# A change to a kernel

A Trainium2 kernel in raw Bass. Each change is traced through the code before it is run; then its result is given, and at the end why.

## The inputs

From the reference program:

~~~python
D_MODEL = 1024
BATCH = 1
SEQ = 256
DEPTH = 2
N_MIXERS = 2
MLA_HEADS = 8
MLA_Q_RANK = 384
MLA_KV_RANK = 256
MLA_NOPE_DIM = 128
MLA_ROPE_DIM = 64
MLA_V_DIM = 128
ROPE_THETA = 10000.0
MOBA_HEADS = 8
MOBA_HEAD_DIM = D_MODEL // MOBA_HEADS
MOBA_BLOCK = 256
MOBA_TOP_K = 3
REL_BUCKETS = 32
REL_MAX_DISTANCE = 1024
D_FF = 4 * D_MODEL
Q_BLOCK = 128
RMS_EPS = 1e-6
N_MLA_LAYERS = (DEPTH + 1) // 2
N_MOBA_LAYERS = DEPTH // 2
DEPTH_2 = 1
GRID_W = 64
CTX_LEN = 256
EPS = 1e-6
NA_HEADS = 8
HEAD_DIM = 64
NA_WIDTH = NA_HEADS * HEAD_DIM
NA_ROWS = 8
NA_COLS = 16
SSD_HEADS = 8
SSD_HEAD_DIM = 64
SSD_WIDTH = SSD_HEADS * SSD_HEAD_DIM
SSD_GROUPS = 2
SSD_STATE = 128
SSD_CONV = 3
SSD_CHUNK = 128
GN = SSD_GROUPS * SSD_STATE
XBC_WIDTH = SSD_WIDTH + 2 * GN
MIX_WIDTH = NA_WIDTH + SSD_WIDTH
IN_WIDTH = 3 * NA_WIDTH + SSD_WIDTH + XBC_WIDTH + 2 * SSD_HEADS
D_FF_2 = 2816
FFN_CONV = 3
_drawn_inputs = setup_inputs
def setup_inputs(seed=0):
    out = dict(first_inputs(seed))
    for name, value in second_inputs(seed + 1).items():
        if name != "x":
            out[name + "_2"] = value
    return out
def setup_inputs(seed=0):
    import zlib
    import numpy as np
    out = dict(_drawn_inputs(seed))
    spreads = {}
    factors = {'mla_q_a_norm': 5.154,
     'mla_kv_a_norm': 3.461,
     'mla_q_nope_norm': 5.835,
     'mla_q_rope_norm': 8.0,
     'mla_k_nope_norm': 7.248,
     'mla_k_rope_norm': 8.0,
     'moba_q_norm': 8.0,
     'moba_k_norm': 8.0,
     'ctx_2': 5.284,
     'ada_b_2': 4.563,
     'norm1_w_2': 3.671,
     'rpb_2': 8.0,
     'ssd_conv_b_2': 57.518,
     'a_log_2': 3.469,
     'ssd_d_2': 64.0,
     'ssd_norm_w_2': 5.502,
     'norm2_w_2': 3.37,
     'ffn_conv_b_2': 35.345}
    for name, (base, spread) in spreads.items():
        noise = np.random.default_rng([zlib.crc32(name.encode()), seed]).standard_normal(out[name].shape)
        drawn = base * np.exp(spread * noise) if base else spread * noise
        out[name] = __import__('jax').numpy.asarray(drawn.astype(out[name].dtype))
    for name, factor in factors.items():
        out[name] = (out[name] * factor).astype(out[name].dtype)
    return out
~~~

## The kernel

This version passes the check below. Parts that the changes do not touch are left out, as marked.

~~~python
import math
from contextlib import ExitStack
import numpy as np
import concourse.bass as bass
from concourse import mybir
F32 = mybir.dt.float32
F32R = mybir.dt.float32r
I32 = mybir.dt.int32
ALU = mybir.AluOpType
ACT = mybir.ActivationFunctionType
AX = mybir.AxisListType
P = 128
T = 256
D = 1024
KD = D // P
# ... lines 16 to 23 left out
KF2 = FF2 // P
# ... lines 25 to 27 left out
COLS = dict(attn_norm=16, mlp_norm=16, c_norm=5, q_nope=1, k_nope=1, moba_q=1, moba_k=1, norm1=8, norm2=8,
            ada_cols=32, conv_w=24, conv_b=8, fconv_w=3 * KF2, fconv_b=KF2, ssd_norm=4, c=8, c_ctx=8)
ROWS = dict(q_rope=ROPE, k_rope=ROPE, dt_bias=16, a_log=16, ssd_d=8)
CONSTS = dict(ident=128, upto=256, since=256, after=128, before=128, ones=128, causal=384, grid=128, inv_freq=32)
# ... lines 32 to 45 left out
def alternate(steps):
    seq = [(0, 0), (0, 1), (1, 0)]
    for s in range(1, steps):
        seq += [(0, s + 1)] if s + 1 < steps else []
        seq.append((1, s))
    return seq
# ... lines 52 to 58 stand in the diff
    small, at = {}, 0
    for name, n in SMALL:
        small[name] = at
        at += n
    chunk, unit, down = 0, 0, 0
    first_chunk, first_unit, released = {}, {}, []
    for name, n, units, group in GEMMS:
        first_chunk[name], first_unit[name] = chunk, unit
        if name in MLPS:
            for is_down, step in alternate(n // 2):
                if not is_down:
                    released.append(("gemm", unit + up_step(name, step) + 1))
# ... lines 71 to 73 left out
                else:
                    released.append(("small", small[MLPS[name]] + 4))
        else:
            per = units * group // n
            for j in range(n):
                if (j + 1) % group:
                    down += 1
                    released.append(("down", down))
                else:
                    released.append(("gemm", unit + per * (j // group + 1)))
        chunk += n
        unit += units
# ... lines 86 to 91 stand in the diff
        if name == "z":
            first_unit["na_o"], first_unit["y"] = unit, unit + 2
            unit += 6
# ... lines 95 to 101 stand in the diff
HID0 = dict(mlp0=0, mlp1=16, glu=32)
RAW = ("m0", "h1", "m1")
HC_ORDER = (2, 3, 0, 1)
def causal_order():
    seq = [("S", 0), ("S", 1), ("S", 2)]
    for h in range(H):
# ... lines 108 to 140 left out
def program(nc, weights, x_in, ctx_in, cols_in, rows_in, consts_in, pos_col_in, t5_pos_in, t5_cols_in, rpb_in, gates_dram,
            final_dram, t5_dram, out):
    with ExitStack() as stack:
        def sbuf(name, shape, dt=F32):
            return stack.enter_context(nc.sbuf_tensor(name, shape, dt))
        def sem(name):
            return stack.enter_context(nc.semaphore(name))
# ... lines 148 to 153 left out
        gates = sbuf("gates", [P, 2, D])
# ... lines 155 to 158 left out
        stat = sbuf("stat", [P, 384])
# ... lines 160 to 186 left out
        xn = view(work, 4096, 2, D)
        part = view(arena, 4096, 16, 512)
        ident = const("ident")
# ... lines 190 to 226 left out
        final = arena[:, 8192:8192 + D]
        raw_down = view(arena, 4096, 2, D)
# ... lines 229 to 238 left out
        def act_pair(which, k, a, n):
            return tuple(acts[:, which, p, k * T + a:k * T + a + n] for p in range(2))
        x_in_sb = sem("x_loaded")
        ctx_in_sb = sem("ctx_loaded")
        params_in, consts_in_sb = sem("params_loaded"), sem("consts_loaded")
        zeros_ready = sem("zero_rows_ready")
        rpb_loaded = sem("rpb_loaded")
        w_loaded = [sem(f"w_loaded{i}") for i in range(2)]
        hi_ready, lo_ready = sem("w_hi_ready"), sem("w_lo_ready")
# ... lines 248 to 253 stand in the diff
        t5_pos_sb, t5_inds, t5_evicted = sem("t5_params_loaded"), sem("t5_indicators"), sem("t5_evicted")
        t5_stored = [sem(f"t5_rows_stored{i}") for i in range(2)]
        t5_bias_in = sem("t5_bias_loaded")
        gemm_free = [sem(f"gemm_free{i}") for i in range(4)]
        small_ready = sem("small_ready")
        small_free = [sem(f"small_free{i}") for i in range(4)]
# ... lines 260 to 262 left out
        x_added, x_sq = sem("gated_product_added"), sem("x_squares_summed")
# ... lines 264 to 270 left out
        means_ready, roots_ready = sem("means_ready"), sem("roots_ready")
# ... lines 272 to 277 left out
        out_ready, stored = sem("out_ready"), sem("stored")
        def gbank(u):
            return ps[u % 4]
        def sbank(u):
            return ps[4 + u % 4]
        def gemm_out(eng, u, i=None):
            eng.wait_ge(gemm_ready, u + 1 if i is None else 4 * i + (u + 1))
        def gemm_gone(eng, u):
            eng.wait_ge(gemm_free[u % 4], u // 4 + 1)
        def small_out(eng, u):
            eng.wait_ge(small_ready, u + 1)
        def small_gone(eng, u):
            eng.wait_ge(small_free[u % 4], u // 4 + 1)
# ... lines 291 to 293 left out
            def step(self, ins):
                ins.then_inc(self.sem, 1)
                self.n += 1
            def settle(self):
                self.eng.wait_ge(self.sem, self.n + self.turn)
# ... lines 299 to 309 left out
        def released(eng, c, i=None, per=0):
            kind, value = RELEASED[c]
            semaphore = {"gemm": gemm_ready, "down": down_used, "small": small_ready}[kind]
            eng.wait_ge(semaphore, value if i is None else per * i + value)
# ... lines 314 to 325 left out
        def value_of(name, n, a=0, m=2):
            at = (0 if name == "hx" else 2048) + 512 * n + T * a
            return att[:, at:at + T * m]
# ... lines 329 to 332 left out
        def _(sp):
            sp.dma_start(x[:, :, :], x_in).then_inc(x_in_sb, 16)
            def load(name, j, i=None, pitch=0):
                c = GC[name] + j
                w, at = weights[name], j
                if c >= 2:
                    sp.wait_ge(lo_ready, c - 1 if i is None else pitch * i + (c - 1))
                src = w[at] if i is None else w[pitch * i + at]
                sp.dma_start(raw[:, c % 2, 0:w.shape[2]], src).then_inc(w_loaded[c % 2], 16)
# ... lines 342 to 356 left out
            sp.dma_start(gates[:, :, :].rearrange("p a b -> p (a b)"), gates_dram).then_inc(gates_in, 16)
# ... lines 358 to 362 left out
            sp.wait_ge(gemm_ready, GU["mlp1"])
            sp.dma_start(ctx, ctx_in).then_inc(ctx_in_sb, 16)
            load_mlp("mlp1", 3, 3)
            sp.wait_ge(ada_used, 24)
            sp.dma_start(bias[:, :], rpb_in).then_inc(rpb_loaded, 16)
# ... lines 368 to 375 left out
            sp.wait_ge(gemm_ready, GU["out"])
            sp.dma_start(final, final_dram).then_inc(final_in, 16)
            def load_down(step, i=None):
                if i is not None or step >= 2:
                    sp.wait_ge(down_lo, step - 1 if i is None else 4 * i + (step - 1))
                w = weights["glu_down"]
                sp.dma_start(raw_down[:, step % 2, :], w[step] if i is None else w[4 * i + step])\
                    .then_inc(down_loaded[step % 2], 16)
            sp.wait_ge(normed, 5)
# ... lines 385 to 388 left out
            with sp.Fori(0, 4) as i:
                for step in range(2, 6):
                    load_down(step, i)
                    load("glu", step + 2, i, 4)
            load_down(18)
            load("glu", 20)
            load_down(19)
            load("glu", 21)
# ... lines 397 to 403 stand in the diff
        def _(pool):
            pool.memset(half[:, :], -0.5).then_inc(pool_step, 1)
            pool.wait_ge(pool_step, 1)
            def roots(first, last):
                for n in range(first, last):
                    a, b = ROOTS[n]
                    pool.wait_ge(means_ready, n + 1)
                    pool.tensor_tensor(stat[:, a:b], stat[:, a:b], half[:, 0:b - a], ALU.pow).then_inc(roots_ready, 1)
# ... lines 412 to 414 left out
            roots(0, 5)
# ... lines 416 to 418 left out
            roots(5, 6)
            for n in range(8):
# ... lines 421 to 426 left out
                for m, (dst, a, b) in enumerate(sums):
                    if m > 1:
                        pool.wait_ge(pool_step, CTX0 + 7 * (n // 2) + 3 * (n % 2) + m)
                    pool.tensor_tensor(dst, a, b, ALU.add).then_inc(pool_step, 1)
# ... lines 431 to 433 left out
            roots(6, 8)
            pool.wait_ge(small_ready, SU["att1"] + 24)
            for j in (12, 13):
                ada_load(j, bias)
            roots(8, 10)
# ... lines 439 to 441 left out
            roots(10, 11)
# ... lines 443 to 446 left out
            small_out(pool, SU["cb"] + 1)
            pool.memset(nqT[1][0:64], 0.0).then_inc(zeros_ready, 1)
            pool.wait_ge(zeros_ready, 3)
            roots(11, len(ROOTS))
        @block.tensor
        def _(pe):
            def small_start(u):
                if u >= 4:
                    pe.wait_ge(small_free[u % 4], u // 4)
            def gemm_start(u, i=None):
                if u >= 4:
                    pe.wait_ge(gemm_free[u % 4], u // 4 if i is None else i + u // 4)
            def weights_in(c, i=None, pitch=0):
                pe.wait_ge(lo_ready, c + 1 if i is None else pitch * i + (c + 1))
# ... lines 461 to 466 left out
            def flip(u, pieces, large=False):
                (gemm_start if large else small_start)(u)
                for at, src in pieces:
                    k, m = src.shape[0], src.shape[1]
                    ins = pe.transpose((gbank if large else sbank)(u)[0:m, at:at + k], src, ident[0:k, 0:k])
                ins.then_inc(gemm_ready if large else small_ready, 1)
            def rows_to_cols(name):
                for t in range(2):
                    pe.wait_ge(normed, t + 1)
# ... lines 476 to 487 stand in the diff
                flip(SU[name] + n, [(P * f, x[:, t, (4 * half + f) * P:(4 * half + f + 1) * P]) for f in range(4)])
            def rows_units(c, u, kts, width, piece, lhs, group=1, i=None, pitch=0, between=None):
                pieces = range(0, width, piece)
                for g in range(group):
                    weights_in(c + g, i, pitch)
                    w = slot(c + g, kts, width)
                    for m, a in enumerate(pieces):
                        for t in range(len(lhs)):
# ... lines 496 to 498 left out
                            for k in range(kts):
                                ins = product(gbank(n)[:, 0:piece], lhs[t](kts * g + k),
# ... lines 501 to 519 left out
            def rows_of(which, kts=0):
                return [lambda k, t=t: act_pair(which, kts + k, t * P, P) for t in range(2)]
            def cols_unit(c, u, feats, which, i=None, pitch=0, start_=True):
                w = slot(c, KD, 256)
                gemm_start(u, i)
                for n, (f, wh) in enumerate(zip(feats, which)):
# ... lines 526 to 539 left out
            def mlp(name, norm, steps, tiles, turns, after=None, then=None):
                c0, u0, d0 = GC[name], GU[name], SU[MLPS[name]]
# ... lines 542 to 548 left out
                def down(n, s, i=None):
                    weights_in(c0 + n, i, 8)
                    pe.wait_ge(act_lo, LO0[name] + s + 1 if i is None else 4 * i + (LO0[name] + s + 1))
                    w = slot(c0 + n, tiles, D)
                    for half_ in range(2):
                        for t in range(2):
# ... lines 555 to 560 left out
                            if i is None and s == steps - 1:
                                ins.then_inc(small_ready, 1)
# ... lines 563 to 581 left out
            def t5_products(b):
                pe.wait_ge(t5_inds, b + 1)
                for n in range(6):
# ... lines 585 to 588 left out
                    pe.matmul(sbank(u)[0:32, :], t5w[:, 1, :], ind, start=False, stop=True).then_inc(small_ready, 1)
            def causal_attention(name, scores, value, count):
                for kind, h in seq_c:
# ... lines 592 to 599 left out
                    else:
# ... lines 601 to 604 left out
                        pe.matmul(sbank(u)[:, P:T], value(1, h), pt[:, T:384], start=False, stop=True)\
                            .then_inc(small_ready, 1)
# ... lines 607 to 638 left out
            def scores0(u, h):
# ... lines 640 to 644 left out
                pe.matmul(b[:, T:384], qpT[a:a + 64, h // 2, 0:P], kpT[a:a + 64, 0:P], start=False, stop=True)\
                    .then_inc(small_ready, 1)
# ... lines 647 to 680 left out
            def scores1(u, h):
                b = sbank(u)
                pe.matmul(b[:, 0:T], q1T[:, h, P:T], k1T[:, h, :], start=True, stop=True)
                pe.matmul(b[:, T:384], q1T[:, h, 0:P], k1T[:, h, 0:P], start=True, stop=True)\
                    .then_inc(small_ready, 1)
# ... lines 686 to 711 left out
            pe.wait_ge(act_lo, LO["hc"] - 2)
# ... lines 713 to 715 left out
            pe.wait_ge(act_lo, LO["hc"])
# ... lines 717 to 730 left out
            for j in range(2):
# ... lines 732 to 734 left out
                if j == 0:
# ... lines 736 to 740 left out
                    ins.then_inc(small_ready, 1)
# ... lines 742 to 748 left out
            def cumulative():
# ... lines 750 to 756 left out
                pe.matmul(b[0:16, T:T + P], dA(0), const("since", P, P), start=False, stop=True).then_inc(small_ready, 1)
            def cumulative_columns():
# ... lines 759 to 763 left out
                ins.then_inc(small_ready, 1)
# ... lines 765 to 772 left out
                ins.then_inc(small_ready, 1)
            def context_states():
                small_gone(pe, SU["xsrow"] + 4)
                pe.wait_ge(xw_ready, 4)
                for d in range(2):
# ... lines 778 to 783 left out
                    ins.then_inc(small_ready, 1)
            def state_products():
                for g in range(2):
# ... lines 787 to 791 left out
                    ins.then_inc(small_ready, 1)
# ... lines 793 to 831 left out
            for kind, i in seq_w:
                if kind == "S":
# ... lines 834 to 838 left out
                    pe.matmul(sbank(u)[:, 0:T], ident, bias[:, (8 * t + h) * T:(8 * t + h + 1) * T],
                              start=False, stop=True).then_inc(small_ready, 1)
# ... lines 841 to 857 left out
                elif kind == "G":
                    u = window_unit(kind, i)
                    small_start(u)
                    for d in range(2):
                        ins = pe.matmul(sbank(u)[:, d * T:(d + 1) * T], repeated(ident, 8 * d + i, P),
                                        cum_rows[:, d * T:(d + 1) * T], start=True, stop=True)
                    ins.then_inc(small_ready, 1)
                elif kind == "Y":
# ... lines 866 to 870 left out
                    for t, parts in enumerate(([(0, 0), (384, 0), (512, 1)], [(128, 0), (256, 1), (640, 1)])):
                        for m, (at, tile) in enumerate(parts):
                            ins = pe.matmul(gbank(yu + t)[:, i * 64:(i + 1) * 64], wm[:, at:at + P],
# ... lines 874 to 878 left out
                elif kind == "F":
                    t, d = i // 2, i % 2
                    u = window_unit(kind, i)
                    small_start(u)
# ... lines 883 to 885 left out
                    ins.then_inc(small_ready, 1)
                else:
                    if i == 0:
                        pe.wait_ge(normed, 5)
                    flip(window_unit(kind, i), [(T * a + P * t, yrow[:, t, (2 * i + a) * P:(2 * i + a + 1) * P])
                                                for a in range(2) for t in range(2)])
            for n in range(2):
                small_gone(pe, window_unit("T", n))
# ... lines 894 to 901 stand in the diff
                    first_up(GC["glu"], GU["glu"], "m2", 2, 1)
                    return
                cols_unit(GC["glu"] + s, GU["glu"] + s, (0, 1), (0, 0), i)
            def down(s, i=None):
# ... lines 906 to 924 stand in the diff
                    up(s + 1, i)
                    down(s, i)
            down(KF2 - 1)
        @block.scalar
        def _(act):
            act.dma_start(post[:, :], t5_pos_in).then_inc(t5_pos_sb, 16)
# ... lines 931 to 935 left out
            def copy(out_, in_, scale=None):
                if scale is None:
                    return act.activation(out_, in_, ACT.Copy)
                return act.activation(out_, in_, ACT.Copy, scale=scale)
            def split_hi(c, i=None, pitch=0):
                loads = 16 * (c // 2 + 1)
                act.wait_ge(w_loaded[c % 2], loads if i is None else 8 * pitch * i + loads)
# ... lines 943 to 949 left out
            def empty(u, dst, n=512, scale=None, a=0):
                gemm_out(act, u)
                src = gbank(u)[:, a:a + n]
                copy(dst, src, scale).then_inc(gemm_free[u % 4], 1)
            def small_empty(u, dst, n=512, scale=None):
                small_out(act, u)
                copy(dst, sbank(u)[:, 0:n], scale).then_inc(small_free[u % 4], 1)
# ... lines 957 to 960 left out
            def pair_empty(u, dst, scale=None):
                small_out(act, u)
                copy(dst, halves(u), scale).then_inc(small_free[u % 4], 1)
            def cols_hi(name, which=0, ns=range(4)):
                for n in ns:
                    k, t = place(name, n)
                    if which:
                        gemm_gone(act, GU[name] + n)
                    else:
# ... lines 970 to 976 stand in the diff
                    two_hi(name, n)
            def x_squares(units, ns, small=False, gated=None):
                for n in ns:
                    if gated is None:
                        (small_gone if small else gemm_gone)(act, units + n)
                    else:
                        act.wait_ge(x_added, gated + n + 1)
                    t, a = n % 2, 512 * (n // 2)
                    act.activation(xn[:, t, a:a + 512], x[:, t, a:a + 512], ACT.Square,
                                   accum_out=stat[:, 72 + n:73 + n]).then_inc(x_sq, 1)
            def norm_second_tile(root):
                act.wait_ge(roots_ready, root)
                copy(xn[:, 1, :], x[:, 1, :], stat[:, 1:2]).then_inc(x_normed[1], 1)
            def project_to_x(name, gated=None):
                for j in range(4):
                    if j < 3:
                        used(GC[name] + j)
                    if j % 2:
                        x_squares(GU[name], (j - 1, j), gated=gated)
            def project_and_cols(name, to):
                used(GC[name])
                used(GC[name] + 1)
                x_squares(GU[name], range(2))
# ... lines 1000 to 1002 left out
                x_squares(GU[name], range(2, 4))
# ... lines 1004 to 1018 left out
            def t5_evict(b):
                for n in range(6):
# ... lines 1021 to 1024 left out
                    act.activation(t5_rows(b)[:, 512 * n:512 * (n + 1)], sbank(u)[0:32, :], ACT.Identity,
                                   bias=t5c[0:32, 65:66]).then_inc(small_free[u % 4], 1)
# ... lines 1027 to 1062 left out
            for name, dst, each, per in (("mla_uq", q0, 192, 2), ("mla_ukv", kv, 256, 4)):
                for m in range(8):
# ... lines 1065 to 1073 left out
                    act.activation(sq, src, ACT.Square).then_inc(sq_ready, 1)
                    copy(dst[:, t, 2 * each * p:2 * each * (p + 1)], gbank(u)[:, 0:2 * each])\
                        .then_inc(gemm_free[u % 4], 1)
# ... lines 1077 to 1086 left out
            def causal_attention(name, count):
                def probabilities(h):
                    b = h % 2
                    act.wait_ge(max_ready, count + h + 1)
                    for tile, a, n in ((1, 0, 256), (0, 256, 128)):
                        ins = act.activation(att[:, 1024 + 512 * b + a:1024 + 512 * b + a + n],
                                             att[:, 512 * b + a:512 * b + a + n], ACT.Exp,
                                             bias=stat[:, 56 + 2 * b + tile:57 + 2 * b + tile],
                                             accum_out=stat[:, 60 + 2 * b + tile:61 + 2 * b + tile])
# ... lines 1096 to 1118 left out
            def square_relu(name, beside=None, peel=0):
                def hidden(s, i=None):
                    u = GU[name] + up_step(name, s)
                    act.activation(relu_t[:, s % 2, :], gbank(u)[:, :], ACT.Relu).then_inc(gemm_free[u % 4], 1)
                    act.wait_ge(gemm_free[u % 4], u // 4 + 1 if i is None else i + (u // 4 + 1))
                    hi = acts[:, 1, 0, 512 * (s % 2):512 * (s % 2) + 512]
                    if name == "mlp0":
                        act.activation(hi, relu_t[:, s % 2, :], ACT.Square).then_inc(hidden_hi, 1)
                        return
                    act.activation(square_t[:, s % 2, :], relu_t[:, s % 2, :], ACT.Square).then_inc(squared, 1)
                    act.wait_ge(squared, s + 1 if i is None else 4 * i + (s + 1))
# ... lines 1130 to 1150 left out
            act.wait_ge(roots_ready, 7)
            c0, u0 = GC["qkv"], GU["qkv"]
            with act.Fori(0, 2) as i:
                for j in range(4):
                    used(c0 + j, i, 4)
                    for m in range(j - 1, j + 1) if j % 2 else ():
# ... lines 1157 to 1161 left out
                        copy(qkv[:, m % 2, bass.ds(i * 1024 + 512 * (m // 2), 512)], gbank(u)[:, :],
                             stat[:, m % 2:m % 2 + 1])\
                            .then_inc(gemm_free[u % 4], 1)
# ... lines 1165 to 1219 left out
            act.activation(tmp(7), sbank(u)[:, 0:64], ACT.Exp).then_inc(small_free[u % 4], 1)
# ... lines 1221 to 1223 left out
            for j in range(2):
# ... lines 1225 to 1229 left out
                copy(nkT[:, 2 * j:2 * j + 2, T:2 * T], gbank(u)[:, :].rearrange("p (a b) -> p a b", a=2))\
                    .then_inc(gemm_free[u % 4], 1)
# ... lines 1232 to 1235 left out
            for n in range(2):
# ... lines 1237 to 1239 left out
                copy(pair(nqT[1], n)[64:128], halves(u)[64:128], 0.125).then_inc(small_free[u % 4], 1)
# ... lines 1241 to 1243 left out
            for t in range(2):
                u = GU["z"] + t
                gemm_out(act, u)
                act.activation(sz[:, t, :], gbank(u)[:, :], ACT.Silu).then_inc(gemm_free[u % 4], 1)
            def pair_out(p):
                u = pair_unit(p)
                gemm_out(act, u)
                copy(acts[:, 1, 0, p * T:(p + 1) * T], gbank(u)[:, 0:T]).then_inc(out_hi, 1)
            for i in range(2 * H + 1):
                if i < 2 * H:
                    u = window_unit("S", i)
                    act.wait_ge(max_ready, 2 * H + i + 1)
                    act.activation(att[:, 1024 + 512 * (i % 2):1536 + 512 * (i % 2)], sbank(u)[:, :], ACT.Exp,
                                   bias=stat[:, 56 + i % 2:57 + i % 2], accum_out=stat[:, 60 + i % 2:61 + i % 2])\
                        .then_inc(small_free[u % 4], 1)
                if 2 <= i < H + 2:
                    h = i - 2
                    small_gone(act, window_unit("G", h))
                    act.activation(E[h % 2], E[h % 2], ACT.Exp).then_inc(seg_exp, 1)
                if i:
                    h, t = (i - 1) // 2, (i - 1) % 2
                    u = window_unit("P", i - 1)
                    small_out(act, u)
                    copy(view(att, 2048 + 1024 * (h % 2), 4, T)[:, :, t * P:(t + 1) * P], halves(u, 4, P))\
                        .then_inc(small_free[u % 4], 1)
                if i >= 6 and i % 4 == 2:
                    pair_out(i // 4 - 1)
            for n in range(2):
                u = window_unit("T", n)
                small_out(act, u)
# ... lines 1274 to 1281 left out
            modulated_hi("m2")
            used(GC["out"] + 3)
            def glu(s, i=None):
                u, b, k = GU["glu"] + s, s % 2, 0 if i is None else i
                w = cols[:, bass.ds(12 * k + (CA["fconv_w"] + 3 * s + 1), 1)]
                bb = cols[:, bass.ds(4 * k + (CA["fconv_b"] + s), 1)]
                released(act, GC["glu"] + s, i, 4)
                act.activation(gact[:, b, :], gbank(u)[:, 0:T], ACT.Identity, scale=w, bias=bb).then_inc(glu_mid, 1)
                if s + 2 < KF2:
                    split_hi(GC["glu"] + s + 2, i, 4)
                act.wait_ge(glu_taps, 4 * k + (s + 1))
# ... lines 1293 to 1299 stand in the diff
            glu(0)
            with act.Fori(0, 4) as i:
                for s in range(1, 5):
# ... lines 1303 to 1309 stand in the diff
            step, settle = st.step, st.settle
            roots = []
            def means_of(at, widths):
                a = at
                for n, width in widths:
                    ins = v.tensor_scalar(stat[:, a:a + n], stat[:, a:a + n], 1.0 / width, EPS, ALU.mult, ALU.add)
                    a += n
                    if (n, width) != widths[-1] or a - at != sum(w[0] for w in widths):
                        step(ins)
                ins.then_inc(means_ready, 1)
                roots.append((at, a))
                assert roots[-1] == ROOTS[len(roots) - 1]
            def inverse_rms(at, widths):
                means_of(at, widths)
                v.wait_ge(roots_ready, len(roots))
            def sum_squares(src, junk, at):
                step(v.tensor_tensor_reduce(out=junk, in0=src, in1=src, scale=1.0, scalar=0.0, op0=ALU.mult,
                                            op1=ALU.add, accum_out=stat[:, at:at + 1]))
            def norm_rows(src, dst, junk):
# ... lines 1329 to 1331 left out
                inverse_rms(0, [(2, D)])
                for t in range(2):
                    v.tensor_scalar(dst[:, t, :], src[:, t, :], stat[:, t:t + 1], None, ALU.mult).then_inc(normed, 1)
            def means_of_x(norm):
                v.wait_ge(x_sq, 4 * norm)
                step(v.tensor_tensor(stat[:, 0:2], stat[:, 72:74], stat[:, 74:76], ALU.add))
                settle()
                means_of(0, [(2, D)])
            def sum_squares_of_x(norm):
                means_of_x(norm)
                v.wait_ge(roots_ready, len(roots))
            def squared_root(root):
                v.wait_ge(roots_ready, root)
                step(v.tensor_tensor(stat[:, 4:6], stat[:, 0:2], stat[:, 0:2], ALU.mult))
                settle()
            def norm_x(norm):
                sum_squares_of_x(norm)
                v.tensor_scalar(xn[:, 0, :], x[:, 0, :], stat[:, 0:1], None, ALU.mult).then_inc(x_normed[0], 1)
            def split_lo(c, i=None, pitch=0):
                v.wait_ge(hi_ready, c + 1 if i is None else pitch * i + (c + 1))
# ... lines 1352 to 1360 left out
            def cols_scale(name, n, gain, shift=None, large=False):
                u, (k, _) = (GU if large else SU)[name] + n, place(name, n)
                free = (gemm_free if large else small_free)[u % 4]
                dst = quarters_of(n)
                (gemm_out if large else small_out)(v, u)
                src = (gbank if large else sbank)(u)[:, :].rearrange("p (a b) -> p a b", a=4)
                g = spread(gain[:, k:k + 4], 1, P)
                if shift is None:
                    v.tensor_tensor(dst, src, g, ALU.mult).then_inc(free, 1)
                else:
                    step(v.tensor_tensor(dst, src, g, ALU.mult))
                    settle()
                    v.tensor_tensor(dst, dst, spread(shift[:, k:k + 4], 1, P), ALU.add).then_inc(free, 1)
            def cols_lo(name, n, which=0):
                k, t = place(name, n)
                v.wait_ge(act_hi, HI0[name] + n + 1)
                v.tensor_tensor(tokens_of(which, 1, k, t), quarters_of(n), tokens_of(which, 0, k, t).bitcast(F32),
# ... lines 1378 to 1382 left out
                    if n < 4:
                        cols_scale(name, n, gain, shift)
                    if n:
                        cols_lo(name, n - 1)
            def two_lo(name, n, hi, which=0):
                v.wait_ge(act_hi, hi)
# ... lines 1389 to 1403 stand in the diff
                        two_values(name, n, gain, shift)
                    if n:
                        two_lo(name, n - 1, HI0[name] + n)
            def scaled_lo(name, n, k0, tiles, gain, hi):
                u = SU[name] + n
                v.wait_ge(act_hi, hi)
# ... lines 1410 to 1416 left out
                ins.then_inc(small_free[u % 4], 1)
            def add_scaled(u, n):
                half, t = n // 2, n % 2
                dst = x[:, t, 512 * half:512 * (half + 1)]
                small_out(v, u)
                v.scalar_tensor_tensor(dst, sbank(u)[:, :], stat[:, 4 + t:5 + t], dst, ALU.mult, ALU.add)\
                    .then_inc(small_free[u % 4], 1)
            def add_units(units, ns, small=False, gate=None):
                free, bank = (small_free, sbank) if small else (gemm_free, gbank)
                for n in ns:
                    u, half, t = units + n, n // 2, n % 2
                    dst = x[:, t, 512 * half:512 * (half + 1)]
                    (small_out if small else gemm_out)(v, u)
                    if gate is None:
                        v.tensor_tensor(dst, bank(u)[:, :], dst, ALU.add).then_inc(free[u % 4], 1)
                    else:
                        tm = att[:, 512 * n:512 * (n + 1)]
                        v.tensor_tensor(tm, bank(u)[:, :], gates[:, gate, 512 * half:512 * (half + 1)], ALU.mult)\
                            .then_inc(free[u % 4], 1)
                for n in ns:
                    (small_gone if small else gemm_gone)(v, units + n)
                if gate is not None:
                    for n in ns:
                        half, t = n // 2, n % 2
                        dst = x[:, t, 512 * half:512 * (half + 1)]
                        v.tensor_tensor(dst, dst, att[:, 512 * n:512 * (n + 1)], ALU.add).then_inc(x_added, 1)
                    v.wait_ge(x_added, 4 * gate + max(ns) + 1)
# ... lines 1444 to 1484 left out
            def t5_indicator(b):
                if b:
                    v.wait_ge(small_ready, SU["t5b"] + 6 * (b - 1) if b > 1 else SU["t5a"] + 6)
# ... lines 1488 to 1534 left out
            v.tensor_scalar(cosines, cosines, math.pi / 2, None, ALU.add).then_inc(angles, 1)
# ... lines 1536 to 1575 left out
            def scale_q_nope(t):
                if t == 0:
                    v.wait_ge(roots_ready, 3)
# ... lines 1579 to 1600 left out
            for n in range(16):
# ... lines 1602 to 1615 left out
                v.tensor_reduce(stat[:, at:at + 2], sq[:, :, 0:NOPE], AX.X, ALU.add).then_inc(sq_used, 1)
# ... lines 1617 to 1633 left out
            v.wait_ge(roots_ready, 4)
            scale_k_nope(0)
            v.wait_ge(roots_ready, 5)
            scale_k_nope(1)
            used(GC["mla_ukv"] + 1)
            def causal_attention(name, scale, bias_of, count):
                def logits(h):
# ... lines 1641 to 1644 left out
                    v.scalar_tensor_tensor(lg, sbank(u)[:, 0:384], scale, bias_of(h), ALU.mult, ALU.add)\
                        .then_inc(small_free[u % 4], 1)
# ... lines 1647 to 1659 left out
                def head_lo(h):
                    u = SU[name] + unit_c[("O", h)]
                    v.wait_ge(out_hi, count + h + 1)
                    v.tensor_tensor(acts[:, 1, 1, h * T:(h + 1) * T], sbank(u)[:, 0:T],
                                    acts[:, 1, 0, h * T:(h + 1) * T].bitcast(F32), ALU.subtract)\
                        .then_inc(small_free[u % 4], 1)
# ... lines 1666 to 1675 left out
            def square_relu(name):
                def hidden(s, i=None):
                    u, b = GU[name] + s, s % 2
                    if name == "mlp0":
                        v.wait_ge(gemm_free[u % 4], u // 4 + 1 if i is None else i + (u // 4 + 1))
                        step(v.tensor_tensor(square_t[:, b, :], relu_t[:, b, :], relu_t[:, b, :], ALU.mult))
                        settle()
                    v.wait_ge(hidden_hi, HID0[name] + s + 1 if i is None else 4 * i + (HID0[name] + s + 1))
# ... lines 1684 to 1688 left out
            def ada_half(layer, n, i=None):
# ... lines 1690 to 1693 left out
                chunk, half_ = 6 * layer + j // 2, j % 2
                land = bias if layer else att
                v.wait_ge(ada_in[half_], 32 * k + 16 * (chunk + 1))
# ... lines 1697 to 1712 left out
            def gate_out(u, g):
                gemm_out(v, u)
                dst = gates[:, g // 2, 512 * (g % 2):512 * (g % 2) + 512]
                v.tensor_tensor(dst, gbank(u)[:, :], dst, ALU.add).then_inc(gemm_free[u % 4], 1)
            def modulation(layer, n):
# ... lines 1718 to 1721 left out
                if layer == 0:
                    step(v.tensor_tensor(adac[:, 0:16], gbank(u)[:, 0:16], col("ada_cols", 0, 16), ALU.add))
                    v.tensor_tensor(adac[:, 32:48], gbank(u)[:, 16:32], col("ada_cols", 0, 16), ALU.add)\
                        .then_inc(gemm_free[u % 4], 1)
                else:
                    v.tensor_tensor(adac[:, 16:32], gbank(u)[:, 0:16], col("ada_cols", 16, 16), ALU.add)\
                        .then_inc(gemm_free[u % 4], 1)
# ... lines 1729 to 1754 left out
            with v.Fori(0, 2) as i:
                for j in range(4):
                    used(GC["qkv"] + j, i, 4)
                    for m in range(j - 1, j + 1) if j % 2 else ():
                        v.wait_ge(sq_ready, 4 * i + (17 + m))
                        sq = att[:, 512 * (m % 2):512 * (m % 2) + 512].rearrange("p (a b) -> p a b", a=4)
                        v.tensor_reduce(stat[:, bass.ds(8 * i + (8 + 16 * (m % 2) + 4 * (m // 2)), 4)], sq, AX.X,
                                        ALU.add).then_inc(sq_used, 1)
# ... lines 1763 to 1812 left out
            v.tensor_copy(cum, gbank(u)[0:16, :]).then_inc(gemm_free[u % 4], 1)
            conv_units = [(GU["xs"] + f, xsT[:, f, :], 2) for f in range(4)] \
                + [(GU["bc"] + g, BT[:, g, :], 2) for g in range(2)] + [(GU["bc"] + 2 + g, CT[:, g, :], 1) for g in range(2)]
            def outer_taps(n):
# ... lines 1817 to 1825 left out
                v.scalar_tensor_tensor(y[:, :, 0:T - 1], src[:, :, 1:T], col("conv_w", 3 * n + 2, 1), y[:, :, 0:T - 1],
                                       ALU.mult, ALU.add).then_inc(gemm_free[u % 4], 1)
# ... lines 1828 to 1831 left out
            v.tensor_tensor(z_.rearrange("p (a b) -> p a b", a=4), sbank(u)[:, 0:64].rearrange("p (a b) -> p a b", a=4),
                            spread(row("dt_bias"), 0, 4), ALU.add).then_inc(small_free[u % 4], 1)
# ... lines 1834 to 1836 left out
            v.tensor_scalar(uz, ez, 1.0, None, ALU.add).then_inc(sp_u, 1)
# ... lines 1838 to 1858 left out
            def rotate(n):
# ... lines 1860 to 1863 left out
                for k, (a, r) in enumerate(((0, 0), (1, 1), (1, 0), (0, 1))):
                    ins = v.tensor_tensor(tm[k], src[:, :, 32 * a:32 * a + 32],
                                          spread(grid[:, 64 * t + 32 * r:64 * t + 32 * r + 32], 0, heads_), ALU.mult)
                    if k == 3:
                        ins.then_inc(gemm_free[u % 4], 1)
# ... lines 1869 to 1881 left out
            v.tensor_copy(cum, sbank(u)[0:16, :]).then_inc(small_free[u % 4], 1)
# ... lines 1883 to 1885 left out
            v.tensor_copy(stat[:, 256:320], sbank(u)[:, 0:64]).then_inc(small_free[u % 4], 1)
# ... lines 1887 to 1907 left out
            for g in range(2):
# ... lines 1909 to 1917 left out
                v.tensor_tensor(cbm[:, g, 640:768], b[:, 384:512], since, ALU.mult).then_inc(small_free[u % 4], 1)
# ... lines 1919 to 1935 left out
            def pair_lo(p):
                u = pair_unit(p)
                v.wait_ge(out_hi, 2 * H + p + 1)
                v.tensor_tensor(acts[:, 1, 1, p * T:(p + 1) * T], gbank(u)[:, 0:T],
                                acts[:, 1, 0, p * T:(p + 1) * T].bitcast(F32), ALU.subtract)\
                    .then_inc(gemm_free[u % 4], 1)
            parts = ((0, 256, 0, 0), (256, 384, 128, 1), (384, 512, 256, 0), (512, 768, 256, 1))
            def decay(h):
# ... lines 1944 to 1951 left out
                for n, (a, e, src, t) in enumerate(parts):
# ... lines 1953 to 1955 left out
                    if n == 3:
                        ins.then_inc(small_free[u % 4], 1)
# ... lines 1958 to 1978 left out
            def carried_rows(n):
# ... lines 1980 to 1984 left out
                v.tensor_tensor(heads(tm), heads(sbank(u)[:, :]), spread(stat[:, c:c + 8], 1, 64), ALU.mult)\
                    .then_inc(small_free[u % 4], 1)
# ... lines 1987 to 1989 left out
            def gated_rows(t):
# ... lines 1991 to 1993 left out
                v.tensor_tensor(yrow[:, t, :], gbank(u)[:, :], yrow[:, t, :], ALU.add).then_inc(gemm_free[u % 4], 1)
# ... lines 1995 to 2002 left out
            def rows_scaled():
                v.wait_ge(roots_ready, len(roots))
# ... lines 2005 to 2032 left out
            for n in range(2):
# ... lines 2034 to 2042 left out
                ins.then_inc(small_free[u % 4], 1)
# ... lines 2044 to 2046 left out
            modulated_lo("m2", adac[:, 56:64], adac[:, 16:24])
            v.wait_ge(act_lo, LO["m2"])
            used(GC["out"] + 3)
            def glu(s, i=None):
                u, b, k = GU["glu"] + s, s % 2, 0 if i is None else i
                v.wait_ge(glu_mid, 4 * k + (s + 1))
                for tap in (0, 2):
                    w = cols[:, bass.ds(12 * k + (CA["fconv_w"] + 3 * s + tap), 1)]
                    y = gact[:, b, 1:T] if tap == 0 else gact[:, b, 0:T - 1]
                    src = gbank(u)[:, 0:T - 1] if tap == 0 else gbank(u)[:, 1:T]
                    if tap:
                        settle()
                    ins = v.scalar_tensor_tensor(y, src, w, y, ALU.mult, ALU.add)
# ... lines 2060 to 2063 left out
                if s + 2 < KF2:
                    split_lo(GC["glu"] + s + 2, i, 4)
                v.wait_ge(glu_act, 4 * k + (s + 1))
                v.tensor_tensor(prod_t[:, b, :], gbank(u)[:, T:2 * T], gact[:, b, :], ALU.mult)\
                    .then_inc(gemm_free[u % 4], 1)
                v.wait_ge(hidden_hi, 4 * k + (HID0["glu"] + s + 1))
                v.tensor_tensor(acts[:, 1, 1, 512 * b:512 * b + T], prod_t[:, b, :],
                                acts[:, 1, 0, 512 * b:512 * b + T].bitcast(F32), ALU.subtract).then_inc(act_lo, 1)
# ... lines 2072 to 2077 stand in the diff
                for s in range(1, 5):
                    glu(s, i)
# ... lines 2080 to 2091 stand in the diff
    large = exact + (np.log(n.astype(np.float32) / np.float32(exact)) / np.float32(math.log(1024 / exact))
                     * np.float32(BUCKETS - exact)).astype(np.int32)
    bucket = np.where(n < exact, n, np.minimum(large, BUCKETS - 1))
    return np.array([0] + [n[bucket >= b][0] for b in range(1, BUCKETS)], np.float32)
def constants():
    i = np.arange(P)
# ... lines 2098 to 2103 left out
    put("ident", np.eye(P))
# ... lines 2105 to 2216 left out
~~~

## The check

Each version is built for the chip and then run in the instruction-level simulator with its race detector on. The run must end, and the outputs must be finite and agree with the reference within bounds. A version can fail by a data race, a semaphore race, a deadlock, NaN or inf, wrong values, a read of memory that it has not written, or a refusal by the build. The simulator fills memory that was never written with NaN and refuses most reads of bytes that still belong to an earlier tile.

## Change 1, to the kernel above

~~~diff
--- before.py
+++ after.py
@@ -52,7 +52,7 @@
 SMALL = [("t5a", 6), ("h0", 4), ("t5b", 18), ("cT", 3), ("kpe", 1), ("qn", 4), ("qp", 2), ("kn", 4), ("att0", 24), ("m0", 4), ("d0", 4),
          ("h1", 4), ("q1", 4), ("k1", 4), ("att1", 24), ("m1", 4), ("d1", 4), ("hx", 4), ("dtrow", 1),
          ("cum", 1), ("cumcol", 1), ("later", 1), ("xsrow", 5), ("state", 2), ("cb", 2),
-         ("nq", 2), ("nk", 2), ("na", 46), ("m2", 4), ("d2", 4)]
+         ("nq", 2), ("nk", 2), ("na", 46), ("d2", 4)]
 def up_step(name, step):
     return step + 4 if (name, step) == ("mlp1", 15) else step
 def plan():
@@ -86,6 +86,9 @@
         if name == "mlp0":
             first_unit["ada0"] = unit
             unit += 3
+        if name == "out":
+            first_unit["m2"] = unit
+            unit += 4
         if name == "mlp1":
             first_unit["ada1"], first_unit["hc"] = unit + 4, unit - 1
             unit += 7
@@ -95,7 +98,7 @@
     return first_chunk, first_unit, released, small
 MLPS = {"mlp0": "d0", "mlp1": "d1"}
 GC, GU, RELEASED, SU = plan()
-ROOTS = [(0, 2), (2, 8), (8, 40), (40, 48), (48, 56), (0, 2), (0, 2), (8, 40), (0, 2), (0, 2), (0, 2), (0, 2), (0, 2), (0, 2)]
+ROOTS = [(0, 2), (2, 8), (8, 40), (40, 48), (48, 56), (0, 2), (0, 2), (8, 40), (0, 2), (0, 2), (0, 2), (0, 2), (0, 2), (0, 1), (1, 2)]
 HI0 = dict(h0=0, cT=4, m0=7, h1=11, m1=15, hc=19, hx=23, yT=27, m2=29)
 LO = dict(h0=4, m0=8, h1=28, m1=32, hc=52, hx=56, m2=60)
 LO0 = dict(mlp0=8, mlp1=32, glu=60)
@@ -248,6 +251,7 @@
         gemm_ready, down_used = sem("gemm_ready"), sem("chunk_used")
         out_hi, hidden_hi, glu_taps = sem("head_out_hi_ready"), sem("hidden_hi_ready"), sem("glu_outer_taps")
         down_loaded = [sem(f"glu_down_loaded{i}") for i in range(2)]
+        down_gated = sem("glu_down_gated")
         down_hi, down_lo, glu_used = sem("glu_down_hi"), sem("glu_down_lo"), sem("glu_down_used")
         act_hi, act_lo = sem("activation_hi_ready"), sem("activation_lo_ready")
         final_in, gates_in = sem("final_loaded"), sem("gates_loaded")
@@ -397,7 +401,7 @@
             load_down(20)
             load_down(21)
             for t in range(2):
-                sp.wait_ge(out_ready, t + 1)
+                sp.wait_ge(out_ready, 2 * (t + 1))
                 sp.dma_start(out[:, t, :], xn[:, t, :]).then_inc(stored, 16)
             sp.wait_ge(stored, 32)
         @block.gpsimd
@@ -476,12 +480,12 @@
                     for half in range(2):
                         flip(SU[name] + 2 * t + half,
                              [(P * f, xn[:, t, (4 * half + f) * P:(4 * half + f + 1) * P]) for f in range(4)])
-            def pairs_to_cols(name, norm):
+            def pairs_to_cols(name, norm, large=False):
                 for t in range(2):
                     pe.wait_ge(x_normed[t], norm)
                 for n in range(4):
-                    flip(SU[name] + n, [(T * a + P * t, xn[:, t, (2 * n + a) * P:(2 * n + a + 1) * P])
-                                        for a in range(2) for t in range(2)])
+                    flip((GU if large else SU)[name] + n, [(T * a + P * t, xn[:, t, (2 * n + a) * P:(2 * n + a + 1) * P])
+                                                           for a in range(2) for t in range(2)], large)
             def flip_x(name, units, n, small=False):
                 half, t = n // 2, n % 2
                 (small_gone if small else gemm_gone)(pe, units + n)
@@ -894,8 +898,14 @@
             for p in range(4):
                 gemm_gone(pe, pair_unit(p))
             rows_gemm("out", 4, 4, 512, 512, rows_of(1), 2)
-            pairs_to_cols("m2", 2)
             d0 = SU["d2"]
+            for half_ in range(2):
+                for t in range(2):
+                    u = d0 + 2 * half_ + t
+                    small_start(u)
+                    pe.wait_ge(x_added, 2 * half_ + t + 1)
+                    pe.matmul(sbank(u)[:, :], ident, x[:, t, 512 * half_:512 * half_ + 512], start=True, stop=False)
+            pairs_to_cols("m2", 2, True)
             def up(s, i=None):
                 weights_in(GC["glu"] + s, i, 4)
                 if i is None and s == 0:
@@ -906,19 +916,17 @@
                 pe.wait_ge(act_lo, LO0["glu"] + s + 1 if i is None else 4 * i + (LO0["glu"] + s + 1))
                 pe.wait_ge(down_lo, s + 1 if i is None else 4 * i + (s + 1))
                 at = 2 * (s % 2)
-                for half_ in range(2):
-                    for t in range(2):
+                for t in range(2):
+                    for half_ in range(2):
                         ins = product(sbank(d0 + 2 * half_ + t)[:, :], act_pair(1, at, t * P, P),
                                       tuple(split_down[:, p, 512 * half_:512 * half_ + 512] for p in range(2)),
-                                      i is None and s == 0, i is None and s == KF2 - 1)
+                                      False, i is None and s == KF2 - 1)
                         if i is None and s == KF2 - 1:
                             ins.then_inc(small_ready, 1)
                 if i is not None or s < KF2 - 1:
                     ins.then_inc(glu_used, 1)
             up(0)
             up(1)
-            for u in range(d0, d0 + 4):
-                small_start(u)
             down(0)
             with pe.Fori(0, 5) as i:
                 for s in range(1, 5):
@@ -970,7 +978,8 @@
                         small_gone(act, SU[name] + n)
                     copy(tokens_of(which, 0, k, t), quarters_of(n)).then_inc(act_hi, 1)
             def two_hi(name, n, which=0):
-                (gemm_gone if which else small_gone)(act, (GU if which else SU)[name] + n)
+                large = name in ("hc", "m2")
+                (gemm_gone if large else small_gone)(act, (GU if large else SU)[name] + n)
                 copy(two_of(which, 0, n), value_of(name, n)).then_inc(act_hi, 1)
             def modulated_hi(name):
                 for n in range(4):
@@ -1293,7 +1302,7 @@
                 act.activation(gact[:, b, :], gact[:, b, :], ACT.Silu).then_inc(glu_act, 1)
                 act.wait_ge(gemm_free[u % 4], u // 4 + 1 + k)
                 copy(acts[:, 1, 0, 512 * b:512 * b + T], prod_t[:, b, :]).then_inc(hidden_hi, 1)
-                act.wait_ge(down_loaded[b], 32 * k + 16 * (s // 2 + 1))
+                act.wait_ge(down_gated, 4 * k + s + 1)
                 if s:
                     act.wait_ge(glu_used, 4 * k + s)
                 copy(split_down[:, 0, :], raw_down[:, b, :]).then_inc(down_hi, 1)
@@ -1303,7 +1312,12 @@
                     glu(s, i)
             for s in range(17, KF2):
                 glu(s)
-            x_squares(SU["d2"], range(4), gated=4)
+            for t in range(2):
+                for half_ in range(2):
+                    n, a = 2 * half_ + t, 512 * half_
+                    act.wait_ge(small_ready, SU["d2"] + 2 * t + half_ + 1)
+                    act.activation(xn[:, t, a:a + 512], sbank(SU["d2"] + n)[:, :], ACT.Square,
+                                   accum_out=stat[:, 72 + n:73 + n]).then_inc(x_sq, 1)
         @block.vector
         def _(v):
             st = Steps(v, dve_step)
@@ -1389,15 +1403,16 @@
                 v.tensor_tensor(two_of(which, 1, n), value_of(name, n), two_of(which, 0, n).bitcast(F32), ALU.subtract)\
                     .then_inc(act_lo, 1)
             def two_values(name, n, gain, shift, which=0):
-                u = (GU if which else SU)[name] + n
-                (gemm_out if which else small_out)(v, u)
+                large = name in ("hc", "m2")
+                u = (GU if large else SU)[name] + n
+                (gemm_out if large else small_out)(v, u)
                 for a in range(2):
                     f = 2 * n + a
-                    ins = v.tensor_scalar(value_of(name, n, a, 1), (gbank if which else sbank)(u)[:, T * a:T * (a + 1)],
+                    ins = v.tensor_scalar(value_of(name, n, a, 1), (gbank if large else sbank)(u)[:, T * a:T * (a + 1)],
                                           gain[:, f:f + 1], shift[:, f:f + 1], ALU.mult, ALU.add)
                     if a == 0:
                         step(ins)
-                ins.then_inc((gemm_free if which else small_free)[u % 4], 1)
+                ins.then_inc((gemm_free if large else small_free)[u % 4], 1)
             def modulated_lo(name, gain, shift):
                 for n in range(5):
                     if n < 4:
@@ -2072,6 +2087,13 @@
                 v.wait_ge(down_hi, 4 * k + (s + 1))
                 v.tensor_tensor(split_down[:, 1, :], raw_down[:, b, :], split_down[:, 0, :].bitcast(F32), ALU.subtract)\
                     .then_inc(down_lo, 1)
+                if s + 1 < KF2:
+                    gate_down(s + 1, i)
+            def gate_down(s, i=None):
+                b, k = s % 2, 0 if i is None else i
+                v.wait_ge(down_loaded[b], 32 * k + 16 * (s // 2 + 1))
+                v.tensor_tensor(raw_down[:, b, :], raw_down[:, b, :], gates[:, 1, :], ALU.mult).then_inc(down_gated, 1)
+            gate_down(0)
             glu(0)
             with v.Fori(0, 4) as i:
                 st.enter(i, 4)
@@ -2080,12 +2102,25 @@
             st.leave(4)
             for s in range(17, KF2):
                 glu(s)
-            add_units(SU["d2"], range(4), small=True, gate=1)
-            sum_squares_of_x(6)
+            def mean_of_tile(t):
+                v.wait_ge(x_sq, 22 + 2 * t)
+                step(v.tensor_tensor(stat[:, t:t + 1], stat[:, 72 + t:73 + t], stat[:, 74 + t:75 + t], ALU.add))
+                settle()
+                means_of(t, [(1, D)])
+                return len(roots)
+            def rows_out(t, half_):
+                u, a = SU["d2"] + 2 * half_ + t, 512 * half_
+                v.scalar_tensor_tensor(xn[:, t, a:a + 512], sbank(u)[:, :], stat[:, t:t + 1], final[:, a:a + 512],
+                                       ALU.mult, ALU.mult).then_inc(out_ready, 1)
+            root = mean_of_tile(0)
             v.wait_ge(final_in, 16)
-            for t in range(2):
-                v.scalar_tensor_tensor(xn[:, t, :], x[:, t, :], stat[:, t:t + 1], final, ALU.mult, ALU.mult)\
-                    .then_inc(out_ready, 1)
+            v.wait_ge(roots_ready, root)
+            rows_out(0, 0)
+            root = mean_of_tile(1)
+            rows_out(0, 1)
+            v.wait_ge(roots_ready, root)
+            rows_out(1, 0)
+            rows_out(1, 1)
 def t5_thresholds():
     n = np.arange(1, 4096)
     exact = BUCKETS // 2
~~~

### Trace

1. The hunks in order.
 - `SMALL` loses `("m2", 4)`, so `SU["d2"]` takes the number m2 had.
 - `plan()` reserves four gemm units "m2" after "out", so `GU["glu"]` rises by 4.
 - `ROOTS` ends in (0,1), (1,2) instead of (0,2), giving 15 entries.
 - A new semaphore `down_gated` appears.
 - SP waits `out_ready` 2 and 4 instead of 1 and 2.
 - `pairs_to_cols` gets `large`.
 - PE seeds four d2 banks with `x` through `ident`, and the m2 flips go to gbanks.
 - `down` loops t outside, half inside, with start always False. The late `small_start` loop goes.
 - `two_hi` and `two_values` pick the bank family by name.
 - ACT waits `down_gated`. Its final squares read PSUM and write `xn` and `stat[72:76]`.
 - DVE gains `gate_down`, `mean_of_tile` and `rows_out`. The d2 `add_units` goes.

2. Unit numbering. "out" ends with `unit += units`, then `first_unit["m2"] = unit; unit += 4`. Glu units move by 4, so `u % 4` is unchanged and `u // 4` is one higher. Is each gemm bank freed once more to match? The last instruction of `two_values` increments `gemm_free[u % 4]` for each of n = 0..3, one per bank. Each `flip(..., True)` increments `gemm_ready` once, so glu's wait on `gemm_ready` at u+1 still fits. `RELEASED` for glu is computed from the shifted `unit`. In loops the stride is four units and one free per bank per trip, as before. This closes.

3. Small numbering. The old m2 flips used the numbers that d2 now has, with the same `small_start` test `small_free[u%4] >= u//4`. Each "na" unit must have been freed, which is what the old m2 flips also required. `small_ready` stands at `SU["d2"]` before the last down, because seeding increments nothing. On s = 21, `ins.then_inc(small_ready, 1)` fires in the order (t,half) = (0,0), (0,1), (1,0), (1,1). ACT waits `SU["d2"] + 2*t + half_ + 1`, which is +1, +2, +3, +4 in the same order, and reads bank `d2 + 2*half_ + t`. The orders agree.

4. Seeding. Does PE read `x` before the "out" result is added? `add_units(..., gate=...)` increments `x_added` once per n. The old d2 call used gate 1 with `gated=4`, so the "out" additions account for 1..4. PE waits `2*half_+t+1` = n+1 before reading `x[:, t, 512*half_:...]`, which is exactly the slice written for n. Nothing writes `x` afterwards, since the d2 addition is gone. DVE's additions wait only for "out" units that PE has already issued, so no cycle forms.

5. PSUM flags. The seed matmul has `start=True, stop=False` over all 512 columns of the bank. The Trainium skill ("PSUM — Partial Sum Buffer") says `first_mm` overwrites and sets the bits, and a later matmul without it accumulates. Every down product passes False, and the transposes now go to gbanks 0–3, so no later start clears banks 4–7. PE matmuls start and complete in program order. The fp32 operands are 128 by 128 against 128 by 512, one bank of output. `ident` is also the stationary operand of the `bias` matmul, which joins a group with start False. The seed is legal.

6. `large = name in ("hc", "m2")`. Could an hc or hx call change family? hx is in `SMALL`; hc has only a `first_unit` entry in the gemm plan, so it already needed `GU`. m2 has only a `GU` entry now. `modulated_hi("m2")` calls `two_hi(name, n)`, whose `gemm_gone` matches the free in step 2. `act_hi` and `act_lo` counts do not change. In `two_hi`, `which` now selects only the destination.

7. Gate algebra. The old form was x + gate·(h·W), with the gate per output column. `gates[:, 1, :]` is [P, D], multiplied into `raw_down[:, b, :]` of [P, D], the down rows by output columns. Scaling columns of W gives the same result. It precedes both hi and lo splits: ACT copies hi after `down_gated`, and DVE subtracts after `down_hi`, so lo uses the gated value. Gates were completed by the same engine in `gate_out`, whose `gemm_free` increments gate later PE units that DVE has since waited for.

8. `gate_down` counts. `gate_down(0)` waits `down_loaded[0]` 16 and makes `down_gated` 1, and ACT `glu(0)` waits 1. DVE `glu(0)` ends with gate 1: `down_loaded[1]` 16, count 2. In the loop with i=0, s=4, gate 5 waits `down_loaded[1]` 16·3 = 48, the third odd load. With i=3, s=4, it waits 96+48 = 144, the ninth odd load, which is step 17. The count becomes 18, and ACT `glu(17)` waits 18. At s = 20, gate 21 waits 16·11 = 176; s = 21 gates nothing. Total 22. It contains no `step`, so `st.enter(i, 4)` and `st.leave(4)` keep their count.

9. Could `gate_down(s+1)` wait for a load that needs DVE to go on? Load s+1 waits `down_lo >= s`, given by `glu(s-1)`. Before it SP issues `load("glu", s+2)`, which waits for `split_lo` of glu chunk s, done in `glu(s-2)`. At the start, the lines around the first loads are left out, but `load("glu", 3)` would need only chunk 1 split, and that belongs before `glu`, whose first `split_lo` is chunk 2. The loads can complete. A reload of buffer b (step s+2) waits `down_lo >= s+1`, after the ACT and DVE reads of step s. Neither a cycle nor an overwrite appears.

10. PE `down` order. `glu_used` still follows the last matmul of the step, so `split_down` is not replaced early. Changing which bank comes first alters no sum.

11. Early squares. ACT now writes `xn[:, 0, :]` while PE may still compute tile 1 from `split_down` and `acts`. Does `xn`, which is `view(work, 4096, 2, D)`, share bytes with them? `raw_down` is in arena at 4096–6144 and `final` at 8192, but the declarations of `split_down` and `acts` are left out, so the printed lines show no overlap. The m2 flips that read `xn` precede all glu units, so that hazard is closed.

12. Final statistics. `sum_squares_of_x(6)` waited 24, so 20 increments precede. After t=0 there are 22, and DVE waits 22 and reads columns 72 and 74, which are n=0 and n=2. For t=1 it waits 24 and reads 73 and 75. `settle()` follows the `step`, then `means_of(t, [(1, D)])` appends (t, t+1), matching `ROOTS[13]` and `ROOTS[14]`. Pool runs to `len(ROOTS)` with `half[:, 0:1]` and waits `means_ready` 14 and 15. DVE waits the returned 14 and 15 before using `stat[:, t:t+1]`.

13. Output. `rows_out` reads one PSUM tensor and one SBUF tensor, which is legal for VectorE. The Trainium skill ("PSUM — Partial Sum Buffer") forbids two engines on one bank and quadrant at once. DVE reads bank n=0 after ACT's squares of tile 0 (`x_sq` 22), while ACT and PE may be on n=1,3; bank n=2 is read after 24, and banks 1,3 are read after 24 and root 15. The overwrite of ACT's junk in `xn` has the same order. SP waits 2 after (0,0), (0,1) and 4 after the other two, and DVE increments in that order.

14. Weighing. No numbered count, bank or value fails. The riskiest new access is PE reading `x` into the d2 banks, closed by `pe.wait_ge(x_added, 2 * half_ + t + 1)`; the residual risk is the unseen placement in step 11. The forecast is that the version passes.

Verdict before the run: it passes the check (chance of passing: 88 in 100).

### Result

The version passed the check. It also gave the right result on a Trainium2 chip.

## Why change 1 passed

A near version deadlocked:

~~~text
DeadlockException: Deadlock detected!
simulate(): machine quiescent with 9 timeline(s) still parked — deadlock:
  The program has branches, so an instruction said to be still to come may never run.
  Core 0: DVE is stuck at I-8074 (TensorTensor, kernel.py:2107): x_squares_summed (Sem146) is 24 and must be >= 26. Everything found on this core that adds to it has run; ACT I-6277 (Activation, kernel.py:1319) is the last in program order.
  Core 0: PL is stuck at I-624 (TensorTensor, kernel.py:415): means_ready (Sem162) is 13 and must be >= 14. DVE I-8076 (TensorScalarPtr, kernel.py:1329) would add 1, but comes 1 instruction after I-8074, where DVE is stuck; 1 more instruction would add to it.
[cut]
~~~

From that version to this one:

~~~diff
--- before.py
+++ after.py
@@ -2104,5 +2104,5 @@
                 glu(s)
             def mean_of_tile(t):
-                v.wait_ge(x_sq, 26 + 2 * t)
+                v.wait_ge(x_sq, 22 + 2 * t)
                 step(v.tensor_tensor(stat[:, t:t + 1], stat[:, 72 + t:73 + t], stat[:, 74 + t:75 + t], ALU.add))
                 settle()
~~~

Splitting the final norm by tile most easily breaks the count on `x_sq`. The removed `sum_squares_of_x(6)` waited `4 * norm` = 24, so 20 increments come before the last four squares. ACT now issues those with t outside and half inside: 21 and 22 belong to tile 0, 23 and 24 to tile 1. `v.wait_ge(x_sq, 22 + 2 * t)` therefore waits 22 before reading `stat` columns 72 and 74, then 24 before 73 and 75. `small_ready` rises in the same order on PE, and the two means match `(0, 1), (1, 2)` in `ROOTS`.

The near version waited `26 + 2 * t`. Its message has `x_squares_summed` at 24 with 26 needed for tile 0, and ACT I-6277 as the last instruction that adds to it. That confirms the total of 24. DVE stuck at I-8074 never reaches I-8076, which would raise `means_ready` from 13, so Pool's wait for 14 is a consequence.

The rule comes from the code and the message: a wait must not exceed the increments that can come before it. The changed sum is also sound: `x` seeds the bank with `start=True`, later products accumulate as the PSUM page states, and `gates[:, 1, :]` multiplies the down rows by output column before both splits.

The trace in hindsight. The forecast was right. Step 12 decided it: 20 earlier increments, then waits of 22 and 24, and roots 14 and 15. The near run confirms the total of 24. Steps 3 and 13 add the matching order of `small_ready` and `out_ready`. Step 4 inferred the "out" call's `x_added` counts 1 to 4, step 9 left the first loads open, and step 11 left open where `split_down` and `acts` lie relative to `xn`. The passing check with its race detector answers all three for the simulator; the chip run separately gave the right result.

To carry over. When one final reduction is split into per-tile ones, count the semaphore's increments before it, and check each new wait against the producer's new order and total.
